# A change to a kernel

A Trainium2 kernel in Tile for eight cores. Each change is traced through the code before it is run; then its result is given, and at the end why.

## The inputs

From the reference program:

~~~python
D_MODEL = 1024
BATCH = 1
SEQ = 512
DEPTH = 1
CHUNK = 64
HEAD_DIM = 64
A_HEADS = 16
A_KV_HEADS = 2
WINDOW = 128
WIN_CHUNKS = -(-WINDOW // CHUNK)
BAND = WIN_CHUNKS * CHUNK
B_HEADS = 16
KV_RANK = 128
IDX_HEADS = 8
IDX_DIM = 64
TOPK_MAX = 256
Q_BLOCK = 128
N_GROUPS = 4
EXPERTS_PER_GROUP = 8
EXPERT_FF = 256
TOP_K_EXPERTS = 2
ALPHA = (2.0 * DEPTH) ** 0.25
BETA = (8.0 * DEPTH) ** -0.25
LN_EPS = 1e-5
RMS_EPS = 1e-6
A_Q_COLS = A_HEADS * HEAD_DIM
A_KV_COLS = A_KV_HEADS * HEAD_DIM
B_Q_COLS = B_HEADS * HEAD_DIM
IDX_Q_COLS = IDX_HEADS * IDX_DIM
SPLIT_SIZES = (A_Q_COLS, A_KV_COLS, A_KV_COLS, B_Q_COLS, KV_RANK, IDX_Q_COLS, IDX_DIM, IDX_HEADS, D_MODEL, D_MODEL)
IN_COLS = sum(SPLIT_SIZES)
V_A_START = A_Q_COLS + A_KV_COLS
V_A_END = V_A_START + A_KV_COLS
kernel_name = "hybrid_swa_dsa_hmoe_block"
_drawn_inputs = setup_float32
def setup_float32(seed: int = 0) -> dict:
    key = jax.random.key(0)
    ks = jax.random.split(key, 20)
    f32 = jnp.float32
    L = DEPTH
    nrm = lambda k, shape, scale: jax.random.normal(k, shape, f32) * scale
    x = jax.random.normal(ks[0], (BATCH, SEQ, D_MODEL), f32)
    w_in = nrm(ks[1], (L, D_MODEL, IN_COLS), D_MODEL ** -0.5)
    w_in = w_in.at[:, :, V_A_START:V_A_END].multiply(BETA)
    return {
        "x": x,
        "w_in": w_in,
        "a_sinks": nrm(ks[2], (L, A_HEADS), 0.5),
        "kv_norm_g": 1.0 + nrm(ks[3], (L, KV_RANK), 0.02),
        "w_uk": nrm(ks[4], (L, KV_RANK, HEAD_DIM), KV_RANK ** -0.5),
        "w_uv": nrm(ks[5], (L, KV_RANK, HEAD_DIM), BETA * KV_RANK ** -0.5),
        "w_branch_a": nrm(ks[6], (L, A_Q_COLS, D_MODEL), A_Q_COLS ** -0.5),
        "w_branch_b": nrm(ks[7], (L, B_Q_COLS, D_MODEL), B_Q_COLS ** -0.5),
        "w_out": nrm(ks[8], (L, D_MODEL, D_MODEL), BETA * D_MODEL ** -0.5),
        "ln1_g": 1.0 + nrm(ks[9], (L, D_MODEL), 0.02),
        "ln1_b": nrm(ks[10], (L, D_MODEL), 0.02),
        "router_group_w": nrm(ks[11], (L, D_MODEL, N_GROUPS), D_MODEL ** -0.5),
        "router_group_b": nrm(ks[12], (L, N_GROUPS), 0.01),
        "router_expert_w": nrm(ks[13], (L, D_MODEL, N_GROUPS, EXPERTS_PER_GROUP), D_MODEL ** -0.5),
        "router_expert_b": nrm(ks[14], (L, N_GROUPS, EXPERTS_PER_GROUP), 0.01),
        "w_gate": nrm(ks[15], (L, N_GROUPS, EXPERTS_PER_GROUP, D_MODEL, EXPERT_FF), D_MODEL ** -0.5),
        "w_up": nrm(ks[16], (L, N_GROUPS, EXPERTS_PER_GROUP, D_MODEL, EXPERT_FF), D_MODEL ** -0.5),
        "w_down": nrm(ks[17], (L, N_GROUPS, EXPERTS_PER_GROUP, EXPERT_FF, D_MODEL), BETA * EXPERT_FF ** -0.5),
        "ln2_g": 1.0 + nrm(ks[18], (L, D_MODEL), 0.02),
        "ln2_b": nrm(ks[19], (L, D_MODEL), 0.02),
    }
def setup_float32(seed=0):
    import zlib
    import numpy as np
    out = dict(_drawn_inputs(seed))
    spreads = {}
    factors = {'a_sinks': 23.016,
     'kv_norm_g': 8.0,
     'router_group_b': 7.249,
     'router_expert_b': 21.327,
     'ln2_g': 8.472,
     'ln2_b': 8.283}
    for name, (base, spread) in spreads.items():
        noise = np.random.default_rng([zlib.crc32(name.encode()), seed]).standard_normal(out[name].shape)
        drawn = base * np.exp(spread * noise) if base else spread * noise
        out[name] = __import__('jax').numpy.asarray(drawn.astype(out[name].dtype))
    for name, factor in factors.items():
        out[name] = (out[name] * factor).astype(out[name].dtype)
    return out
def setup_inputs():
    return {k: jnp.asarray(v).astype(jnp.bfloat16) for k, v in setup_float32(0).items()}
~~~

## The kernel

This version passes the check below.

~~~python
import numpy as np
import ml_dtypes
from concourse import mybir
import concourse.bass as bass
BF = mybir.dt.bfloat16
F32 = mybir.dt.float32
ALU = mybir.AluOpType
ACTF = mybir.ActivationFunctionType
AX = mybir.AxisListType
G8 = [list(range(8))]
ALPHA = 2.0 ** 0.25
BIG = -1e30
TINY = 2.0 ** -100
LN_EPS = 1e-5
RMS_EPS = 1e-6
SLOT0 = np.array([-1536, -1024, 512, 1024])
def input_shard_spec():
    e = ("core_a", "core_b", "hbm")
    return {
        "w_gate": (None, None, e, None, None),
        "w_up": (None, None, e, None, None),
        "w_down": (None, None, e, None, None),
    }
def _consts():
    bf = ml_dtypes.bfloat16
    slopes = 2.0 ** (-8.0 * np.arange(1, 17) / 16.0)
    shi = slopes.astype(bf).astype(np.float64)
    slo = slopes - shi
    s = np.arange(512)
    tk = s // 64 * 64 + s % 8 * 8 + s // 8 % 8
    first, early, late = {"ident": np.eye(128)}, {}, {}
    early["ones"] = np.ones((128, 128))
    wm = np.zeros((128, 3, 64))
    ex = np.zeros((128, 128))
    for hp in range(2):
        for c2 in range(2):
            for h4 in range(4):
                for i in range(8):
                    p = hp * 64 + c2 * 32 + h4 * 8 + i
                    ex[64 + h4 * 2 + hp, p] = 1.0
                    for j in range(1, 4):
                        wm[p, j - 1, (2 * j + c2) * 8 + i] = 1.0
    early["wmask"] = wm.reshape(128, 192)
    early["wexp"] = ex
    al = np.zeros((128, 64))
    ar = np.zeros((128, 512))
    for c in range(8):
        al[c, c * 8:(c + 1) * 8] = 1.0
        ar[c] = np.where(s // 64 > c, BIG, 0.0)
    al[8:10] = 1.0
    ar[8] = -(tk // 8) * 8 * TINY
    ar[9] = -(tk % 8 + 1) * TINY
    early["adml"] = al
    early["admr"] = ar
    tri = np.zeros((128, 128))
    for m in range(128):
        tri[: m % 64, m] = 1.0
    tri[64:] = 0
    late["tri"] = tri
    sd = np.zeros((128, 8, 128))
    q = np.arange(64)[:, None]
    j = np.arange(128)[None, :]
    for c in range(8):
        sd[:64, c] = np.abs(q - j + 64)
    sd[64, 0, :64] = BIG
    late["swad"] = sd.reshape(128, 1024)
    late["offs"] = np.tile(SLOT0[np.arange(32) % 4], (128, 1))
    cm = np.zeros((128, 2, 8))
    rows = np.zeros((3, 128, 16, 8))
    for p in range(128):
        cm[p, p // 64, (p % 64) // 8] = 1.0
        for hp in range(2):
            for R in range(8):
                rows[0, p, hp * 8 + R, p % 8] = 1.0
                rows[1, p, hp * 8 + R, p % 8] = -shi[2 * R + hp]
                rows[2, p, hp * 8 + R, p % 8] = -slo[2 * R + hp]
    late["cm"] = cm.reshape(128, 16)
    for n in range(3):
        late["row%d" % n] = rows[n].reshape(128, 128)
    offs, blobs = {}, []
    for which, parts in enumerate((first, early, late)):
        cols = 0
        for k, v in parts.items():
            offs[k] = (which, cols, v.shape[1])
            cols += v.shape[1]
        blobs.append(np.concatenate(list(parts.values()), axis=1).astype(bf))
    pc = np.zeros((8, 128, 256 + 16 + 512))
    for r in range(8):
        for hh in range(2):
            for qq in range(64):
                pc[r, qq, hh * 64 + qq] = -shi[2 * r + hh]
                pc[r, qq, 128 + hh * 64 + qq] = -slo[2 * r + hh]
            pc[r, hh * 64:(hh + 1) * 64, 256 + 2 * r + hh] = 1.0
        pc[r, 64, 0:128] = 1.0
        for c in range(8):
            for i in range(8):
                d = np.abs(c * 64 + i * 8 + r - tk)
                pc[r, c * 8 + i, 272:] = d - d % 2
                pc[r, 64 + c * 8 + i, 272:] = d % 2
    fb = np.zeros((128, 384), np.float32)
    for k in range(128):
        fb[k, k % 64] = 1.0 / 1024
        fb[k, 64 + k % 64] = 1.0 / 1024
    for m in range(128):
        fb[(m + 64) % 128, 128 + m] = 1.0
        fb[m, 256 + m] = 1.0
    io = np.tile((SLOT0[np.arange(256) // 64] + np.arange(256) % 64)[None], (128, 1)).astype(np.float16)
    return blobs, offs, pc.astype(bf), fb, io
def kernel(tc, ins, outs):
    nc = tc.nc
    V, A, P, T, SP = nc.vector, nc.scalar, nc.gpsimd, nc.tensor, nc.sync
    out = outs[0]
    blobs, off, pc_np, fb_np, io_np = _consts()
    blob_d = [nc.inline_tensor(b, name="kc_blob%d" % n) for n, b in enumerate(blobs)]
    pc_d = nc.inline_tensor(pc_np, name="kc_percore")
    fb_d = nc.inline_tensor(fb_np, name="kc_f32")
    io_d = nc.inline_tensor(io_np, name="kc_iota")
    sb_cm = tc.tile_pool(name="sb", bufs=1)
    ps_cm = tc.psum_pool(name="ps", bufs=1)
    sb = sb_cm.__enter__()
    ps = ps_cm.__enter__()
    E = mybir.EngineType
    ms = tc.manual_schedule(engines={E.PE, E.DVE, E.Activation, E.SP})
    ms.__enter__()
    def st(shape, dt, name, tag=None, bufs=1):
        if tag is None:
            return sb.tile(shape, dt, name=name)
        return sb.tile(shape, dt, name=name, tag=tag, bufs=bufs)
    def pt(name, tag, shape=(128, 512), dt=F32, bufs=None):
        return ps.tile(list(shape), dt, name=name, tag=tag, bufs={"a": 3, "d": 5}[tag])
    def mm(o, l, r, start=True, stop=True, **kw):
        return T.matmul(o, lhsT=l, rhs=r, start=start, stop=stop, **kw)
    def exchange(dst, src, stream, **kw):
        with tc.collective(replica_groups=G8, shared_outs=[dst], sems=1, stream=stream) as cc:
            (r,) = cc.sems
            inc = cc.remote_dma_broadcast_einops(dst, src, remote_sem=r, **kw)
            cc.wait_inc(r, inc, acquire=[dst])
    A2A = "R p S f -> S p R f"
    x = ins["x"][0]
    w_in = ins["w_in"][0].rearrange("(k p) n -> p k n", p=128)
    xv = x.rearrange("(t s) d -> s t d", s=8)
    cmn = [st([128, b.shape[1]], BF, "cmn%d" % n) for n, b in enumerate(blobs)]
    A.dma_start(out=cmn[0][:], in_=blob_d[0][:, :])
    pa = A.partition_id()
    xo = st([64, 1024], BF, "xo")
    A.dma_start(out=xo[:], in_=xv[bass.ds(pa, 1), :, :])
    A.dma_start(out=cmn[1][:], in_=blob_d[1][:, :])
    gp = pa // 4
    def C(name, rows=slice(0, 128)):
        which, o, n = off[name]
        return cmn[which][rows, o:o + n]
    w7 = st([128, 8, 712], BF, "w7", "t_w7")
    for k in range(0, 8, 2):
        SP.dma_start(out=w7[:, k:k + 2, :], in_=w_in[:, k:k + 2, 2304:3016])
    gcol = st([128, 1], BF, "gcol")
    SP.dma_start(out=gcol[:], in_=ins["kv_norm_g"][0:1, :].rearrange("o p -> p o"))
    pid = SP.partition_id()
    xn = st([128, 4, 1024], BF, "xn", "t_xn")
    for t in range(4):
        SP.dma_start(out=xn[:, t, :], in_=x[t * 128:(t + 1) * 128, :])
    wqab = st([128, 2, 8, 128], BF, "wqab", "t_wq")
    wqa, wqb = wqab[:, 0], wqab[:, 1]
    held = SP.dma_start(out=wqb, in_=w_in[:, :, bass.ds(pid * 128 + 1280, 128)])
    SP.dma_start(out=wqa, in_=w_in[:, :, bass.ds(pid * 128, 128)])
    wkv = st([128, 8, 256], BF, "wkv", "t_wkv")
    SP.dma_start(out=wkv[:], in_=w_in[:, :, 1024:1280])
    SP.dma_start(out=cmn[2][:], in_=blob_d[2][:, :])
    pcs = st([128, 784], BF, "pcs")
    SP.dma_start(out=pcs[:], in_=pc_d[bass.ds(pid, 1), :, :])
    DI = pcs[:, 272:784]
    sk16 = st([128, 16], BF, "sk16")
    SP.dma_start(out=sk16[:], in_=ins["a_sinks"][0:1, :].partition_broadcast(128))
    fb = st([128, 384], F32, "fb")
    SP.dma_start(out=fb[:], in_=fb_d[:, :])
    wuk = st([128, 2, 64], BF, "wuk")
    SP.dma_start(out=wuk[:, 0, :], in_=ins["w_uk"][0])
    SP.dma_start(out=wuk[:, 1, :], in_=ins["w_uk"][0])
    wuv = st([128, 64], BF, "wuv")
    SP.dma_start(out=wuv[:], in_=ins["w_uv"][0])
    wga = st([128, 8, 128], BF, "wga")
    SP.dma_start(out=wga[:], in_=w_in[:, :, bass.ds(pid * 128 + 3016, 128)])
    wgb = st([128, 8, 128], BF, "wgb")
    SP.dma_start(out=wgb[:], in_=w_in[:, :, bass.ds(pid * 128 + 4040, 128)])
    Wa = st([128, 8, 1024], BF, "Wa", "t_Wa")
    Wb = st([128, 8, 1024], BF, "Wb", "t_Wb")
    Wo = st([128, 8, 1024], BF, "Wo", "t_Wo")
    big = []
    def load(o, i):
        d = SP.dma_start(out=o, in_=i)
        big.append(d)
        if len(big) > 4:
            tc.add_manual_dep(d.ins, big[-5].ins.name, mybir.DependencyInfo(mybir.DependencyClass.Sync, mybir.DependencyReason.DATA),
                              reason="short queue of loads ahead of the exchanges")
    for W, nm in ((Wa, "w_branch_a"), (Wo, "w_out"), (Wb, "w_branch_b")):
        v = ins[nm][0].rearrange("(k p) n -> p k n", p=128)
        for k in range(8):
            load(W[:, k, :], v[:, k, :])
    xr = st([128, 512], BF, "xr")
    lnt = {}
    for h in range(2):
        SP.dma_start(out=xr[h * 64:(h + 1) * 64, :], in_=xv[bass.ds(pid, 1), :, h * 512:(h + 1) * 512])
    for nm in ("ln1_g", "ln1_b", "ln2_g", "ln2_b"):
        lnt[nm] = st([128, 512], BF, nm)
        for h in range(2):
            SP.dma_start(out=lnt[nm][h * 64:(h + 1) * 64, :],
                         in_=ins[nm][0:1, h * 512:(h + 1) * 512].partition_broadcast(64))
    wr = st([128, 8, 36], BF, "wr")
    SP.dma_start(out=wr[:, :, 0:4], in_=ins["router_group_w"][0].rearrange("(k p) g -> p k g", p=128))
    SP.dma_start(out=wr[:, :, 4:36], in_=ins["router_expert_w"][0].rearrange("(k p) g e -> p k (g e)", p=128))
    lbk = st([128, 8], BF, "lbk")
    SP.dma_start(out=lbk[:], in_=ins["ln1_b"][0:1, :].rearrange("o (k p) -> p (o k)", p=128))
    iot = st([128, 256], mybir.dt.float16, "iot")
    SP.dma_start(out=iot[:], in_=io_d[:, :])
    rb = st([128, 36], BF, "rb")
    SP.dma_start(out=rb[:, 0:4], in_=ins["router_group_b"][0:1, :].partition_broadcast(128))
    SP.dma_start(out=rb[:, 4:36], in_=ins["router_expert_b"][0:1].rearrange("o g e -> o (g e)").partition_broadcast(128))
    eps = st([128, 2], F32, "eps")
    P.memset(eps[:, 0:1], RMS_EPS)
    P.memset(eps[:, 1:2], LN_EPS)
    cap = st([128, 1], F32, "cap")
    P.memset(cap[:], -64.0)
    zt = st([128, 512], BF, "zt")
    V.memset(zt[:], 0.0)
    def keep_warm(n):
        p_w = pt("p_w", "a")
        for _ in range(n):
            mm(p_w[:], zt[:, 0:128], zt[:])
    keep_warm(22)
    p_xo = pt("p_xo", "d", (128, 8, 64), BF)
    for k in range(8):
        T.transpose(p_xo[:, k, :], xo[:, k * 128:(k + 1) * 128], C("ident", slice(0, 64))[:, 0:64])
    xoT = st([128, 8, 64], BF, "xoT")
    keep_warm(3)
    V.tensor_copy(out=xoT[:], in_=p_xo[:])
    warm = st([128, 1], F32, "warm")
    A.activation(out=warm[:], in_=eps[:, 0:1], func=ACTF.Sqrt)
    p_pr = pt("p_pr", "d")
    for k in range(8):
        xk, s1 = xoT[:, k, :], (k == 7)
        mm(p_pr[:, 0:64], w7[:, k, 576:704], xk, k == 0, s1, skip_group_check=True)
        mm(p_pr[0:72, 64:128], w7[:, k, 640:712], xk, False, s1, skip_group_check=True)
        for h in range(4):
            mm(p_pr[:, 128 + h * 64:192 + h * 64], w7[:, k, 128 + h * 128:256 + h * 128], xk, False, s1, skip_group_check=True)
        mm(p_pr[:, 384:448], w7[:, k, 0:128], xk, False, s1, skip_group_check=True)
    def lo_part(o, src, hi):
        return V.tensor_tensor(out=o, in0=src, in1=hi, op=ALU.subtract)
    ki_s = st([128, 2, 64], BF, "ki_s")
    V.tensor_copy(out=ki_s[64:128, 0, :], in_=p_pr[64:128, 0:64])
    A.copy(out=ki_s[0:64, 0, :], in_=p_pr[0:64, 64:128])
    lo_part(ki_s[64:128, 1, :], p_pr[64:128, 0:64], ki_s[64:128, 0, :])
    k_done = lo_part(ki_s[0:64, 1, :], p_pr[0:64, 64:128], ki_s[0:64, 0, :])
    tc.add_manual_dep(held.ins, k_done.ins.name, mybir.DependencyInfo(mybir.DependencyClass.Sync, mybir.DependencyReason.DATA),
                      reason="the keys' exchange goes ahead of the weight loads")
    ki = st([128, 8, 2, 64], BF, "ki")
    exchange(ki[:].rearrange("p r a f -> p r (a f)"), ki_s[:].rearrange("p a f -> p (a f)"), "ki", repeat="R p f -> S p R f")
    whl = st([128, 2, 64], BF, "whl")
    A.copy(out=whl[64:72, 0, :], in_=p_pr[64:72, 64:128])
    lo_part(whl[64:72, 1, :], p_pr[64:72, 64:128], whl[64:72, 0, :])
    sq = st([128, 64], BF, "sq")
    A.activation(out=sq[:], in_=p_pr[:, 384:448], func=ACTF.Square)
    qs = st([128, 2, 8, 4, 8], BF, "qs")
    qsv = [qs[:, a].rearrange("p c h i -> p h c i") for a in range(2)]
    qp = p_pr[:, 128:384].rearrange("p (h c i) -> p h c i", h=4, c=8)
    A.copy(out=qsv[0], in_=qp)
    p_pw = pt("p_pw", "d", (128, 4, 64))
    mm(p_pw[:, 0:2, :], C("wexp", slice(64, 72)), whl[64:72])
    mm(p_pw[:, 2, :], C("ones"), sq[:])
    for h4 in range(4):
        lo_part(qsv[1][:, h4], qp[:, h4], qsv[0][:, h4])
    W3 = st([128, 2, 3, 64], BF, "W3")
    for a in range(2):
        V.tensor_tensor(out=W3[:, a], in0=p_pw[:, a, :].unsqueeze(1).broadcast_to([128, 3, 64]),
                        in1=C("wmask").rearrange("p (j t) -> p j t", j=3), op=ALU.mult)
    xT = st([128, 8, 512], BF, "xT", "t_xT")
    def x_transpose(t):
        p_x = pt("p_x%d" % t, "a", (128, 8, 128), BF)
        for k in range(8):
            T.transpose(p_x[:, k, :], xn[:, t, k * 128:(k + 1) * 128], C("ident"))
        if t >= 2:
            A.copy(out=xT[:, :, t * 128:(t + 1) * 128], in_=p_x[:])
        else:
            V.tensor_copy(out=xT[:, :, t * 128:(t + 1) * 128], in_=p_x[:])
    x_transpose(0)
    x_transpose(1)
    kiv = ki[:].rearrange("p r a (c i) -> p a c r i", c=8)
    rel = []
    p_sh = pt("p_sh", "a", (128, 256))
    al = C("adml", slice(0, 10))
    ar = C("admr", slice(0, 10))
    for half in range(2):
        mm(p_sh[half * 64:(half + 1) * 64, :], al, ar[:, half * 256:(half + 1) * 256], True, False, skip_group_check=True)
    for j in (3, 2, 1):
        n = (2 * j + 2) * 64
        pj = pt("p_ix%d" % j, "d")
        for ix, (a, b) in enumerate(((0, 0), (0, 1), (1, 0))):
            for hp in range(2):
                h0 = hp * 64
                mm(pj[h0:h0 + 64, 0:n], qs[h0:h0 + 64, a, 2 * j:2 * j + 2], kiv[h0:h0 + 64, b, 0:2 * j + 2], ix == 0, ix == 2)
        rj = st([128, 2, n], BF, "rel%d" % j)
        A.activation(out=rj[:, 0, :], in_=pj[:, 0:n], func=ACTF.Relu)
        V.scalar_tensor_tensor(out=rj[:, 1, :], in0=pj[:, 0:n], scalar=0.0, in1=rj[:, 0, :], op0=ALU.max, op1=ALU.subtract)
        rel.append((j, n, rj))
    rs = st([128, 64], F32, "rs")
    A.activation(out=rs[:], in_=p_pw[:, 2, :], func=ACTF.Sqrt, scale=1.0 / 128, bias=eps[:, 0:1])
    A.activation(out=warm[:], in_=eps[:, 0:1], func=ACTF.Exp)
    x_transpose(2)
    x_transpose(3)
    for a, b in ((0, 0), (1, 0), (0, 1)):
        for j, n, rj in rel:
            for half in range(2):
                lo, hi = half * 256, min(n, half * 256 + 256)
                if hi > lo:
                    mm(p_sh[half * 64:(half + 1) * 64, 0:hi - lo], W3[:, a, j - 1, :], rj[:, b, lo:hi], False,
                       b == 1 and (j == 1 or (half == 1 and j == 2)), skip_group_check=True)
    mx = st([128, 129], F32, "mx")
    V.memset(mx[:, 0:1], 1e30)
    cur = st([128, 256], F32, "cur")
    def topk(lo, hi, fill=()):
        fill = list(fill)
        for it in range(lo, hi):
            src = p_sh if it == 0 else cur
            m8 = mx[:, 1 + it * 8:9 + it * 8]
            V.max(out=m8, in_=src[:])
            if fill:
                fill.pop(0)()
            if it < 15:
                V.match_replace(out=cur[:], in_to_replace=m8, in_values=src[:], imm_value=-3e38)
                if fill:
                    fill.pop(0)()
        for f in fill:
            f()
    topk(0, 2)
    V.reciprocal(out=rs[:], in_=rs[:])
    c_s = st([128, 64], BF, "c_s")
    V.scalar_tensor_tensor(out=c_s[:], in0=p_pr[:, 384:448], scalar=gcol[:, 0:1], in1=rs[:], op0=ALU.mult, op1=ALU.mult)
    cT = st([128, 8, 64], BF, "cT")
    exchange(cT[:], c_s[:], "ckv", repeat="R p f -> S p R f")
    wk = st([128, 8, 2, 64], BF, "wk")
    def proj(w, name, tag="a"):
        p = pt(name, tag)
        for k in range(8):
            mm(p[:], w[:, k], xT[:, k, :], k == 0, k == 7)
        return p
    perm = lambda tl: tl.rearrange("p s (c i) -> p c s i", c=8)
    nat = lambda p: p.rearrange("p (c i s) -> p c s i", c=8, s=8)
    for d in range(2):
        A.copy(out=wk[:, :, d, :], in_=wkv[:, :, bass.ds(gp * 64 + d * 128, 64)])
    p_qb = proj(wqb, "p_qb")
    qb_s = st([128, 8, 64], BF, "qb_s")
    A.activation(out=perm(qb_s[:]), in_=nat(p_qb[:]), func=ACTF.Copy, scale=0.125)
    qb = st([128, 8, 64], BF, "qb")
    exchange(qb[:], qb_s[:], "qb", rearrange=A2A)
    dst4 = [st([128, 8, 128], BF, "dst%d" % n) for n in range(4)]
    cmv = C("cm").rearrange("p (a c) -> p a c", a=2)
    for tl, row, ca in ((dst4[0], "row1", (0, 1)), (dst4[1], "row2", (0,)), (dst4[2], "row0", (0,)), (dst4[3], "row0", (1,))):
        if len(ca) == 2:
            for a in range(2):
                h0 = a * 64
                P.tensor_tensor(out=tl[h0:h0 + 64], in0=cmv[h0:h0 + 64, a, :].unsqueeze(2).broadcast_to([64, 8, 128]),
                                in1=C(row, slice(h0, h0 + 64)).unsqueeze(1).broadcast_to([64, 8, 128]), op=ALU.mult)
        else:
            P.tensor_tensor(out=tl[:], in0=cmv[:, ca[0], :].unsqueeze(2).broadcast_to([128, 8, 128]),
                            in1=C(row).unsqueeze(1).broadcast_to([128, 8, 128]), op=ALU.mult)
    dsh, dslo, dsm0, dsm1 = dst4
    p_ka = proj(wk, "p_ka")
    ka = st([128, 576], BF, "ka")
    P.memset(ka[:, 0:64], 0.0)
    A.copy(out=ka[0:64, 64:576], in_=p_ka[0:64, :])
    place = {7: (0, 0), 6: (1, 0), 5: (2, 0), 1: (2, 384), 4: (3, 0), 2: (3, 320), 3: (4, 0), 0: (4, 256)}
    p_d = []
    def dsl(c):
        b, o = place[c]
        return p_d[b][:, o:o + (c + 1) * 64]
    order = [7, 6, 5, 1, 4, 2, 3, 0]
    def d_dist(cs, banks):
        for b in banks:
            p_d.append(pt("p_d%d" % b, "d"))
        for c in cs:
            n = (c + 1) * 64
            mm(dsl(c), dsh[:, c, :], DI[:, 0:n], place[c][1] == 0, False, skip_group_check=True)
            mm(dsl(c), dslo[0:64, c, :], DI[0:64, 0:n], False, False, skip_group_check=True)
    def d_qk(cs):
        for c in cs:
            for hp in range(2):
                h0 = hp * 64
                mm(dsl(c)[h0:h0 + 64, :], qbp[h0:h0 + 64, c, :], kT[h0:h0 + 64, 0:(c + 1) * 64],
                   False, False, skip_group_check=True)
    p_s = [pt("p_s%d" % b, "d", (128, 4, 128)) for b in range(2)]
    swad = C("swad", slice(0, 65)).rearrange("p (c j) -> p c j", c=8)
    for b in range(2):
        mm(p_s[b][:], pcs[0:65, 0:128], swad[:, b * 4:(b + 1) * 4, :], True, False, skip_group_check=True)
        mm(p_s[b][:], pcs[0:64, 128:256], swad[0:64, b * 4:(b + 1) * 4, :], False, False, skip_group_check=True)
    p_kd = pt("p_kd", "d")
    mm(p_kd[64:128, :], C("ident", slice(0, 64))[:, 0:64], ka[0:64, 64:576])
    A.copy(out=ka[64:128, 64:576], in_=p_kd[64:128, :])
    vT = st([128, 576], BF, "vT")
    P.memset(vT[64:128, 0:64], 0.0)
    A.copy(out=vT[64:128, 64:576], in_=p_ka[64:128, :])
    p_qa = proj(wqa, "p_qa")
    qa = st([128, 512], BF, "qa")
    A.activation(out=qa[:], in_=p_qa[:], func=ACTF.Copy, scale=0.125)
    for c in range(8):
        for hh in range(2):
            h0 = hh * 64
            mm(p_s[c // 4][h0:h0 + 64, c % 4, :], qa[h0:h0 + 64, c * 64:(c + 1) * 64],
               ka[h0:h0 + 64, c * 64:c * 64 + 128], False, True, skip_group_check=True)
    p_va = pt("p_va", "a", (128, 8, 64), BF)
    for c in range(8):
        T.transpose(p_va[:, c, :], vT[64:128, c * 64:c * 64 + 128], C("ident", slice(64, 128))[:, 64:128])
    va = st([128, 8, 64], BF, "va")
    A.copy(out=va[:], in_=p_va[:])
    cN = st([128, 512], BF, "cN")
    A.copy(out=cN[:].rearrange("p (c r i) -> p r c i", c=8, r=8), in_=cT[:].rearrange("p r (c i) -> p r c i", c=8))
    d_dist([7, 6, 5, 1], range(3))
    topk(2, 10)
    sinkc = st([128, 1], F32, "sinkc")
    skm = st([128, 16], F32, "skm")
    V.tensor_tensor(out=skm[:], in0=sk16[:], in1=pcs[:, 256:272], op=ALU.mult)
    V.tensor_reduce(out=sinkc[:], in_=skm[:], axis=AX.X, op=ALU.add)
    nm = st([128, 8], F32, "nm")
    for b in range(2):
        V.tensor_reduce(out=nm[:, b * 4:(b + 1) * 4], in_=p_s[b][:], axis=AX.X, op=ALU.max)
    V.tensor_scalar(out=nm[:], in0=nm[:], scalar1=sinkc[:, 0:1], scalar2=-1.0, op0=ALU.max, op1=ALU.mult)
    es = st([128, 8], F32, "es")
    A.activation(out=es[:], in_=nm[:], func=ACTF.Exp, bias=sinkc[:, 0:1])
    pw = st([128, 8, 128], BF, "pw")
    sm = st([128, 8], F32, "sm")
    for c in range(8):
        A.activation(out=pw[:, c, :], in_=p_s[c // 4][:, c % 4, :], func=ACTF.Exp, bias=nm[:, c:c + 1],
                     accum_out=sm[:, c:c + 1])
    p_k = pt("p_k", "a")
    mm(p_k[:], wuk[:], cN[:])
    kT = st([128, 512], BF, "kT")
    A.copy(out=kT[:], in_=p_k[:])
    p_v = pt("p_v", "a", (128, 4, 64))
    for b in range(4):
        mm(p_v[:, b, :], cN[:, b * 128:(b + 1) * 128], wuv[:])
    vv = st([128, 4, 64], BF, "vv")
    A.copy(out=vv[:], in_=p_v[:])
    qbp = st([128, 8, 64], BF, "qbp")
    A.copy(out=qbp[:].rearrange("p c (r i) -> p c r i", r=8), in_=qb[:].rearrange("p r (c i) -> p c r i", c=8))
    d_qk([7, 6, 5, 1])
    topk(10, 13)
    pwn = st([128, 8, 128], BF, "pwn")
    def wnorm(cs):
        for c in cs:
            V.tensor_scalar(out=pwn[:, c, :], in0=pw[:, c, :], scalar1=sm[:, c:c + 1], scalar2=None, op0=ALU.mult)
    gt_s = [st([128, 8, 64], BF, "gt_s%d" % gi) for gi in range(2)]
    gt = [st([128, 8, 64], BF, "gt%d" % gi) for gi in range(2)]
    p_g = {}
    def gate(gi, ks):
        if gi not in p_g:
            p_g[gi] = pt("p_g%d" % gi, "a")
        for k in ks:
            mm(p_g[gi][:], (wga, wgb)[gi][:, k], xT[:, k, :], k == 0, k == 7)
    def gate_send(gi):
        A.activation(out=perm(gt_s[gi][:]), in_=nat(p_g[gi][:]), func=ACTF.Tanh, scale=0.5)
        exchange(gt[gi][:], gt_s[gi][:], "gt%d" % gi, rearrange=A2A)
    pwT = st([128, 8, 128], BF, "pwT")
    oa_s = st([128, 8, 64], BF, "oa_s")
    oa = st([128, 8, 64], BF, "oa")
    p_t = pt("p_pt", "a", (128, 8, 128), BF)
    def w_tr():
        for c in range(8):
            T.transpose(p_t[:, c, :], pwn[:, c, :], C("ident"))
    def w_pv():
        p_oa = pt("p_oa", "a")
        for c in range(8):
            for hh in range(2):
                mm(p_oa[hh * 64:(hh + 1) * 64, c * 64:(c + 1) * 64], va[:, c, :], pwT[:, c, hh * 64:(hh + 1) * 64])
        A.copy(out=perm(oa_s[:]), in_=nat(p_oa[:]))
        exchange(oa[:], oa_s[:], "oa", rearrange=A2A)
    V.tensor_tensor(out=sm[:], in0=sm[:], in1=es[:], op=ALU.add)
    V.reciprocal(out=sm[:], in_=sm[:])
    topk(13, 16, [lambda c=c: wnorm((c,)) for c in range(8)])
    gate(0, range(8))
    gate_send(0)
    w_tr()
    A.copy(out=pwT[:], in_=p_t[:])
    w_pv()
    p_b = pt("p_b", "a")
    mm(p_b[:, 0:129], fb[:, 128:256], mx[:])
    d_dist([4, 2, 3, 0], range(3, 5))
    d_qk([4, 2, 3, 0])
    mn = st([128, 129], F32, "mn")
    V.tensor_tensor(out=mn[:], in0=mx[:], in1=p_b[:, 128::-1], op=ALU.min)
    thr = st([128, 1], F32, "thr")
    V.tensor_reduce(out=thr[:], in_=mn[:], axis=AX.X, op=ALU.max)
    V.tensor_scalar(out=thr[:], in0=thr[:], scalar1=-1e29, scalar2=None, op0=ALU.max)
    MK = st([128, 256], BF, "MK")
    V.tensor_scalar(out=MK[:], in0=p_sh[:], scalar1=thr[:, 0:1], scalar2=BIG, op0=ALU.is_lt, op1=ALU.mult)
    ax = st([128, 512], F32, "ax")
    P.tensor_scalar(out=ax[:], in0=xr[:], scalar1=ALPHA, scalar2=None, op0=ALU.mult)
    for c in order:
        n = (c + 1) * 64
        for half in range(2):
            lo, hi = half * 256, min(n, half * 256 + 256)
            if hi > lo:
                mm(dsl(c)[:, lo:hi], (dsm0, dsm1)[half][:, c, :], MK[:, 0:hi - lo],
                   False, hi == n, skip_group_check=True)
    def branch(W, o, ps_tiles, ns):
        per = 8 // len(ps_tiles)
        for n in ns:
            for k in range(8):
                mm(ps_tiles[n // per][:, n % per, :], W[:, k, n * 128:(n + 1) * 128], o[:, k, :], k == 0, k == 7)
    nmd = st([128, 8], F32, "nmd")
    smd = st([128, 8], F32, "smd")
    p_ob = pt("p_ob", "a")
    pes, pns, pTs, ptt = {}, {}, {}, {}
    def d_max(c):
        V.tensor_reduce(out=nmd[:, c:c + 1], in_=dsl(c), axis=AX.X, op=ALU.max, negate=True)
    def d_exp(c):
        n = (c + 1) * 64
        pes[c] = sb.tile([128, 512], BF, name="pe", tag="pe", bufs=2)
        A.activation(out=pes[c][:, 0:n], in_=dsl(c), func=ACTF.Exp, bias=nmd[:, c:c + 1], accum_out=smd[:, c:c + 1])
    def d_norm(c):
        n = (c + 1) * 64
        V.reciprocal(out=smd[:, c:c + 1], in_=smd[:, c:c + 1])
        pns[c] = sb.tile([128, 512], BF, name="pn", tag="pn", bufs=2)
        V.tensor_scalar(out=pns[c][:, 0:n], in0=pes[c][:, 0:n], scalar1=smd[:, c:c + 1], scalar2=None, op0=ALU.mult)
    def d_tr(c):
        n = (c + 1) * 64
        ptt[c] = pt("p_tt", "a", (128, 4, 128), BF)
        for b in range((n + 127) // 128):
            w = min(128, n - b * 128)
            T.transpose(ptt[c][0:w, b, :], pns[c][:, b * 128:b * 128 + w], C("ident"))
    def d_copy(c, act):
        n = (c + 1) * 64
        pTs[c] = sb.tile([128, 4, 128], BF, name="pT", tag="pT", bufs=2)
        full = n // 128
        parts = [(slice(0, 128), slice(0, full))] if full else []
        if n % 128:
            parts.append((slice(0, 64), slice(full, full + 1)))
        for p0, b0 in parts:
            if act:
                A.copy(out=pTs[c][p0, b0, :], in_=ptt[c][p0, b0, :])
            else:
                V.tensor_copy(out=pTs[c][p0, b0, :], in_=ptt[c][p0, b0, :])
    def d_pv(c):
        n = (c + 1) * 64
        nb = (n + 127) // 128
        for b in range(nb):
            w = min(128, n - b * 128)
            for hp in range(2):
                mm(p_ob[hp * 64:(hp + 1) * 64, c * 64:(c + 1) * 64], vv[0:w, b, :], pTs[c][0:w, b, hp * 64:(hp + 1) * 64],
                   b == 0, b == nb - 1, skip_group_check=True)
    seq = [7, 6, 5, 4, 3, 2, 1, 0]
    on_act = {5, 3, 1}
    ob = st([128, 8, 64], BF, "ob")
    obv = p_ob[:].rearrange("p (c r i) -> p c r i", c=8, r=8)
    mA = st([128, 8, 64], BF, "mA")
    def wout(m, ks, first, last):
        for k in ks:
            for a in range(2):
                mm(p_y[a * 64:(a + 1) * 64, :], m[:, k, :], Wo[:, k, a * 512:(a + 1) * 512], first and k == 0, last and k == 7,
                   skip_group_check=True)
    p_A = []
    for n in range(len(seq) + 3):
        if n < 8:
            d_max(seq[n])
            d_exp(seq[n])
        if 1 <= n < 9:
            d_norm(seq[n - 1])
            d_tr(seq[n - 1])
        if 2 <= n < 10:
            d_copy(seq[n - 2], seq[n - 2] in on_act)
        if n >= 3:
            d_pv(seq[n - 3])
        if n == 2:
            p_A = [pt("p_A", "a", (128, 8, 64))]
        if 2 <= n < 6:
            branch(Wa, oa, p_A, range(2 * n - 4, 2 * n - 2))
        if n == 6:
            V.scalar_tensor_tensor(out=mA[:], in0=gt[0][:], scalar=1.0, in1=p_A[0][:], op0=ALU.add, op1=ALU.mult)
            gate(1, range(0, 3))
        if n == 7:
            gate(1, range(3, 8))
        if n == 9:
            gate_send(1)
        if n in (8, 9, 10):
            if n == 8:
                p_y = pt("p_y", "a")
            wout(mA, {8: range(0, 2), 9: range(2, 5), 10: range(5, 8)}[n], True, False)
        if n == 8:
            A.copy(out=perm(ob[:])[:, 4:8], in_=obv[:, 4:8])
    A.copy(out=perm(ob[:])[:, 0:4], in_=obv[:, 0:4])
    A.activation(out=warm[:], in_=smd[:, 0:1], func=ACTF.Sqrt)
    p_B = [pt("p_B%d" % b, "d", (128, 4, 64)) for b in range(2)]
    mB = st([128, 8, 64], BF, "mB")
    branch(Wb, ob, p_B, range(8))
    for b in range(2):
        V.scalar_tensor_tensor(out=mB[:, b * 4:(b + 1) * 4], in0=gt[1][:, b * 4:(b + 1) * 4], scalar=1.0,
                               in1=p_B[b][:], op0=ALU.add, op1=ALU.mult)
    p_cb = pt("p_cb", "a")
    for k in range(8):
        mm(p_cb[:, 0:36], lbk[:, k:k + 1].broadcast_to([128, 128]), wr[:, k, :], k == 0, k == 7)
    rc = st([128, 36], F32, "rc")
    V.tensor_tensor(out=rc[:], in0=p_cb[:, 0:36], in1=rb[:], op=ALU.add)
    wout(mB, range(8), False, True)
    keep_warm(3)
    wgu = {}
    for j in range(2):
        wgu[0, j] = st([128, 2, 8, 256], BF, "wg%d" % j, ("t_w7", "t_wg")[j])
        wgu[1, j] = st([128, 2, 8, 256], BF, "wu%d" % j, ("t_xn", "t_xT")[j])
        for W, nm_ in ((wgu[0, j], "w_gate"), (wgu[1, j], "w_up")):
            for gg in range(2):
                v = ins[nm_][0, 2 * j + gg, 0].rearrange("(k p) f -> p k f", p=128)
                for k in range(0, 8, 4):
                    load(W[:, gg, k:k + 4, :], v[:, k:k + 4, :])
    wd = st([128, 4, 2, 1024], BF, "wd", "t_Wa")
    for g in range(4):
        v = ins["w_down"][0, g, 0].rearrange("(m p) d -> p m d", p=128)
        for m in range(2):
            load(wd[:, g, m, :], v[:, m, :])
    pair = fb[:, 0:128]
    idf = fb[:, 256:384]
    def ln_stats(v, me, nm):
        jk = st([128, 512], BF, nm + "jk", "t_jk")
        A.activation(out=jk[:], in_=v, func=ACTF.Square, accum_out=me[:, 1:2])
        p_m = pt(nm + "p_m", "a")
        mm(p_m[:, 0:2], pair, me[:])
        if nm == "l1":
            keep_warm(3)
        mu = st([128, 2], F32, nm + "mu")
        V.tensor_copy(out=mu[:], in_=p_m[:, 0:2])
        var = st([128, 1], F32, nm + "var")
        V.scalar_tensor_tensor(out=var[:], in0=mu[:, 0:1], scalar=mu[:, 0:1], in1=mu[:, 1:2],
                               op0=ALU.mult, op1=ALU.subtract)
        A.activation(out=var[:], in_=var[:], func=ACTF.Sqrt, scale=-1.0, bias=eps[:, 1:2])
        return mu, var
    v1 = st([128, 512], F32, "v1", "t_v")
    me1 = st([128, 2], F32, "me1")
    V.scalar_tensor_tensor(out=v1[:], in0=p_y[:], scalar=0.5, in1=ax[:], op0=ALU.mult, op1=ALU.add, accum_out=me1[:, 0:1])
    mu1, r1 = ln_stats(v1[:], me1, "l1")
    A.activation(out=warm[:], in_=r1[:], func=ACTF.Exp)
    t1f = st([128, 512], F32, "t1f", "t_lt")
    V.scalar_tensor_tensor(out=t1f[:], in0=v1[:], scalar=mu1[:, 0:1], in1=lnt["ln1_g"][:], op0=ALU.subtract, op1=ALU.mult)
    V.reciprocal(out=r1[:], in_=r1[:])
    p_tT = pt("p_tT", "d", (128, 4, 128))
    for b in range(4):
        T.transpose(p_tT[:, b, :], t1f[:, b * 128:(b + 1) * 128], idf)
    keep_warm(3)
    tT = st([128, 2, 4, 128], BF, "tT")
    A.copy(out=tT[:, 0], in_=p_tT[:])
    lo_part(tT[:, 1], p_tT[:], tT[:, 0])
    h = st([128, 512], BF, "h")
    V.scalar_tensor_tensor(out=h[:], in0=t1f[:], scalar=r1[:, 0:1], in1=lnt["ln1_b"][:], op0=ALU.mult, op1=ALU.add)
    hall = st([128, 8, 512], BF, "hall", "t_hall")
    exchange(hall[:], h[:], "h", repeat="R p f -> S p R f")
    p_r = pt("p_r", "d")
    for k in range(8):
        for part in range(2):
            for d in range(2):
                mm(p_r[d * 64:(d + 1) * 64, 0:36], tT[:, part, k % 4, (k // 4) * 64:(k // 4) * 64 + 64], wr[:, k, :],
                   k == 0 and part == 0, k == 7 and part == 1, skip_group_check=True)
    keep_warm(9)
    lg = st([128, 36], F32, "lg")
    V.scalar_tensor_tensor(out=lg[:], in0=p_r[:, 0:36], scalar=r1[:, 0:1], in1=rc[:], op0=ALU.mult, op1=ALU.add)
    ngm = st([128, 1], F32, "ngm")
    V.tensor_reduce(out=ngm[:], in_=lg[:, 0:4], axis=AX.X, op=ALU.max, negate=True)
    eg = st([128, 4], F32, "eg")
    sg = st([128, 1], F32, "sg")
    A.activation(out=eg[:], in_=lg[:, 0:4], func=ACTF.Exp, bias=ngm[:, 0:1], accum_out=sg[:])
    oh = st([128, 4], F32, "oh")
    V.tensor_scalar(out=oh[:], in0=lg[:, 0:4], scalar1=ngm[:, 0:1], scalar2=0.0, op0=ALU.add, op1=ALU.is_lt)
    el = st([128, 4, 8], F32, "el")
    V.scalar_tensor_tensor(out=el[:], in0=oh[:].unsqueeze(2).broadcast_to([128, 4, 8]), scalar=BIG,
                           in1=lg[:, 4:36].rearrange("p (g e) -> p g e", g=4), op0=ALU.mult, op1=ALU.add)
    t8 = st([128, 8], F32, "t8")
    V.max(out=t8[:], in_=el[:].rearrange("p g e -> p (g e)"))
    em = st([128, 32], F32, "em")
    V.tensor_scalar(out=em[:], in0=el[:].rearrange("p g e -> p (g e)"), scalar1=t8[:, 0:1], scalar2=None, op0=ALU.subtract)
    ex = st([128, 32], F32, "ex")
    A.activation(out=ex[:], in_=em[:], func=ACTF.Exp)
    we = st([128, 4, 8], F32, "we")
    s2 = st([128, 1], F32, "s2")
    V.scalar_tensor_tensor(out=we[:].rearrange("p g e -> p (g e)"), in0=el[:].rearrange("p g e -> p (g e)"), scalar=t8[:, 1:2],
                           in1=ex[:], op0=ALU.is_ge, op1=ALU.mult, accum_out=s2[:])
    V.tensor_tensor(out=s2[:], in0=s2[:], in1=sg[:], op=ALU.mult)
    V.reciprocal(out=s2[:], in_=s2[:])
    cw_s = st([128, 8, 4], BF, "cw_s")
    V.tensor_scalar(out=cw_s[:].rearrange("p e g -> p g e"), in0=we[:], scalar1=s2[:, 0:1], scalar2=None, op0=ALU.mult)
    cw = st([128, 8, 4], BF, "cw")
    exchange(cw[:], cw_s[:], "cw", rearrange=A2A)
    sel = st([128, 8, 4], BF, "sel")
    V.tensor_scalar(out=sel[:], in0=cw[:], scalar1=0.0, scalar2=None, op0=ALU.is_gt)
    p_rk = pt("p_rk", "d", (128, 8, 4))
    mm(p_rk[:], C("ones", slice(0, 1)), C("offs", slice(0, 1)).rearrange("p (r g) -> p r g", g=4), True, False, skip_group_check=True)
    mm(p_rk[:], C("tri", slice(0, 64)), sel[0:64], False, False, skip_group_check=True)
    for R in range(7):
        mm(p_rk[:, R + 1:8, :], C("ones", slice(0, 64)), sel[0:64, R:R + 1, :].broadcast_to([64, 7 - R, 4]),
           False, R == 6, skip_group_check=True)
    p_cn = pt("p_cn", "a")
    for R in range(8):
        mm(p_cn[:, 0:4], C("ones", slice(0, 64)), sel[0:64, R, :], R == 0, R == 7)
    ov4 = st([128, 4], F32, "ov4")
    ovf = st([128, 1], F32, "ovf")
    A.activation(out=ov4[:], in_=p_cn[:, 0:4], func=ACTF.Relu, bias=cap[:, 0:1], accum_out=ovf[:])
    wt = st([128, 8], BF, "wt")
    with nc.allow_low_precision("each token has one nonzero term"):
        V.tensor_reduce(out=wt[:], in_=cw[:], axis=AX.X, op=ALU.add)
    pg = st([128, 8, 4], F32, "pg")
    V.tensor_tensor(out=pg[:], in0=p_rk[:], in1=sel[:], op=ALU.mult)
    pos = st([128, 8], F32, "pos")
    V.tensor_reduce(out=pos[:], in_=pg[:], axis=AX.X, op=ALU.add)
    PR = st([128, 8, 256], BF, "PR", "t_wq")
    xg = st([128, 8, 256], BF, "xg", "t_wkv")
    Sm = st([128, 2, 512], BF, "Sm")
    ws = st([128, 2], F32, "ws")
    hTm = st([128, 2, 256], BF, "hTm")
    def gather(slots, spare, PR, xg, then=None):
        for R in range(8):
            eng = spare if R == 7 else V
            eng.tensor_scalar(out=PR[:, R, :], in0=iot[:], scalar1=slots[:, R:R + 1], scalar2=None, op0=ALU.is_equal)
        p_xt = [pt("p_xt%d" % b, "d", (128, 2, 256)) for b in range(4)]
        for b2 in range(2):
            for b in (2 * b2, 2 * b2 + 1):
                for R in range(8):
                    for a in range(2):
                        mm(p_xt[a * 2 + b2][:, b % 2, :], hall[a * 64:(a + 1) * 64, R, b * 128:(b + 1) * 128],
                           PR[a * 64:(a + 1) * 64, R, :], R == 0, R == 7, skip_group_check=True)
            if b2 == 0 and then:
                then()
            A.copy(out=xg[:, b2 * 2:b2 * 2 + 2, :], in_=p_xt[b2][:])
            V.tensor_copy(out=xg[:, 4 + b2 * 2:6 + b2 * 2, :], in_=p_xt[2 + b2][:])
    def slot_weights(PR, ws, Sm):
        p_ws = pt("p_ws", "a")
        for j in range(2):
            for R in range(8):
                mm(p_ws[:, j:j + 1], PR[0:64, R, j * 128:(j + 1) * 128], wt[0:64, R:R + 1], R == 0, R == 7)
        p_st = pt("p_st", "a", (128, 2, 512), BF)
        for j in range(2):
            for R in range(8):
                T.transpose(p_st[:, j, R * 64:(R + 1) * 64], PR[0:64, R, j * 128:(j + 1) * 128], C("ident", slice(0, 64))[:, 0:64])
        V.tensor_scalar(out=ws[:], in0=p_ws[:, 0:2], scalar1=0.5, scalar2=None, op0=ALU.mult)
        V.tensor_copy(out=Sm[:], in_=p_st[:])
    def gate_up(xg, hTm):
        for j in range(2):
            p_hg = pt("p_hg", "d", (128, 2, 128))
            p_hu = pt("p_hu", "d", (128, 2, 128))
            for wi, p in ((0, p_hg), (1, p_hu)):
                for gg in range(2):
                    g = 2 * j + gg
                    for m in range(2):
                        for ik, k in enumerate((0, 1, 4, 5, 2, 3, 6, 7)):
                            mm(p[:, m, gg * 64:(gg + 1) * 64], wgu[wi, j][:, gg, k, m * 128:(m + 1) * 128],
                               xg[:, k, g * 64:(g + 1) * 64], ik == 0, ik == 7)
            tg = sb.tile([128, 2, 128], F32, name="tg", tag="tg", bufs=2)
            A.activation(out=tg[:], in_=p_hg[:], func=ACTF.Tanh, scale=0.5)
            qg = sb.tile([128, 2, 128], F32, name="qg", tag="qg", bufs=2)
            V.scalar_tensor_tensor(out=qg[:], in0=tg[:], scalar=1.0, in1=p_hg[:], op0=ALU.add, op1=ALU.mult)
            V.tensor_tensor(out=hTm[:, :, j * 128:(j + 1) * 128], in0=qg[:], in1=p_hu[:], op=ALU.mult)
    def down(hTm, ws, yb):
        for j in range(2):
            for a in range(2):
                p_yd = pt("p_yd", "a")
                for m in range(2):
                    for gg in range(2):
                        g = 2 * j + gg
                        mm(p_yd[gg * 64:(gg + 1) * 64, :], hTm[:, m, g * 64:(g + 1) * 64],
                           wd[:, g, m, a * 512:(a + 1) * 512], m == 0, m == 1)
                o = yb[:, j, a * 512:(a + 1) * 512]
                if a == 0:
                    A.activation(out=o, in_=p_yd[:], func=ACTF.Copy, scale=ws[:, j:j + 1])
                else:
                    V.tensor_scalar(out=o, in0=p_yd[:], scalar1=ws[:, j:j + 1], scalar2=None, op0=ALU.mult)
    def scatter(q, store, yb, Sm):
        for S2 in range(4):
            p_sc = pt("p_sc", "d", (128, 2, 256))
            for S in (2 * S2, 2 * S2 + 1):
                for j in range(2):
                    for a in range(2):
                        mm(p_sc[a * 64:(a + 1) * 64, S % 2, :], Sm[:, j, S * 64:(S + 1) * 64],
                           yb[:, j, a * 512 + q * 256:a * 512 + q * 256 + 256], j == 0 and S % 2 == 0, j == 1, skip_group_check=True)
            store(S2, p_sc)
    over = []
    def load_over():
        over.append(nc.values_load(ovf[0:1, 0:1].bitcast(mybir.dt.int32)) > 0)
    gather(pos, P, PR, xg, load_over)
    spill = [st([128, 8192], BF, "spill%d" % n, tag) for n, tag in enumerate(("t_Wb", "t_Wo"))]
    ysx = spill[0][:, 0:4096].rearrange("p (q s f) -> p q s f", q=2, s=8)
    ybx = spill[0][:, 4096:6144].rearrange("p (j f) -> p j f", j=2)
    PRx = spill[0][:, 6144:8192].rearrange("p (r s) -> p r s", r=8)
    xgx = spill[1][:, 0:2048].rearrange("p (k s) -> p k s", k=8)
    Smx = spill[1][:, 2048:3072].rearrange("p (j t) -> p j t", j=2)
    hTmx = spill[1][:, 3072:3584].rearrange("p (m s) -> p m s", m=2)
    wsx = st([128, 2], F32, "wsx")
    with tc.If(over[0]):
        pos2 = st([128, 8], F32, "pos2")
        V.tensor_copy(out=pos2[:], in_=pos[:])
        V.memset(spill[0][:, 0:4096], 0.0)
        with tc.For_i(0, 7, 1):
            V.tensor_scalar(out=pos2[:], in0=pos2[:], scalar1=-64.0, scalar2=None, op0=ALU.add)
            gather(pos2, V, PRx, xgx)
            slot_weights(PRx, wsx, Smx)
            gate_up(xgx, hTmx)
            down(hTmx, wsx, ybx)
            for q in range(2):
                def add(S2, p, q=q):
                    o = ysx[:, q, 2 * S2:2 * S2 + 2, :]
                    V.tensor_tensor(out=o, in0=o, in1=p[:], op=ALU.add)
                scatter(q, add, ybx, Smx)
    yb = st([128, 2, 1024], BF, "yb", "t_w7")
    slot_weights(PR, ws, Sm)
    gate_up(xg, hTm)
    down(hTm, ws, yb)
    ysb = st([128, 2, 8, 256], BF, "ysrc", "t_wg")
    yrv = st([128, 2, 8, 256], BF, "yrv", "t_hall")
    p_z = pt("p_z", "a")
    for q in range(2):
        def keep(S2, p, q=q):
            o = ysb[:, q, 2 * S2:2 * S2 + 2, :]
            if S2 % 2 == 0:
                A.copy(out=o, in_=p[:])
            else:
                V.tensor_copy(out=o, in_=p[:])
        scatter(q, keep, yb, Sm)
        with tc.If(over[0]):
            V.tensor_tensor(out=ysb[:, q], in0=ysb[:, q], in1=ysx[:, q], op=ALU.add)
        exchange(yrv[:, q], ysb[:, q], "rs%d" % q, rearrange=A2A)
    A.activation(out=warm[:], in_=ws[:, 0:1], func=ACTF.Sqrt)
    for q in range(2):
        for R in range(8):
            mm(p_z[:, q * 256:(q + 1) * 256], C("ident"), yrv[:, q, R, :], R == 0, R == 7)
    v2 = st([128, 512], F32, "v2", "t_v")
    me2 = st([128, 2], F32, "me2")
    V.scalar_tensor_tensor(out=v2[:], in0=h[:], scalar=ALPHA, in1=p_z[:], op0=ALU.mult, op1=ALU.add, accum_out=me2[:, 0:1])
    mu2, r2 = ln_stats(v2[:], me2, "l2")
    t2f = st([128, 512], F32, "t2f", "t_lt")
    V.scalar_tensor_tensor(out=t2f[:], in0=v2[:], scalar=mu2[:, 0:1], in1=lnt["ln2_g"][:], op0=ALU.subtract, op1=ALU.mult)
    V.reciprocal(out=r2[:], in_=r2[:])
    ho = st([128, 2, 256], BF, "ho")
    fin = st([128, 2, 8, 256], BF, "fin", "t_hall")
    ov = out[0].rearrange("(t s) (a q f) -> a q t s f", s=8, a=2, q=2)
    for q in range(2):
        cs = slice(q * 256, q * 256 + 256)
        V.scalar_tensor_tensor(out=ho[:, q], in0=t2f[:, cs], scalar=r2[:, 0:1], in1=lnt["ln2_b"][:, cs], op0=ALU.mult, op1=ALU.add)
        exchange(fin[:, q], ho[:, q], "fin%d" % q, repeat="R p f -> S p R f")
        for a in range(2):
            (SP, A)[a].dma_start(out=ov[a, q], in_=fin[a * 64:(a + 1) * 64, q])
    ms.__exit__(None, None, None)
    ps_cm.__exit__(None, None, None)
    sb_cm.__exit__(None, None, None)
class _null:
    def __enter__(self):
        return self
    def __exit__(self, *a):
        return False
~~~

## The check

Each version is built for the chip and then run in the instruction-level simulator with its race detector on. The run must end, and the outputs must be finite and agree with the reference within bounds. A version can fail by a data race, a semaphore race, a deadlock, NaN or inf, wrong values, a read of memory that it has not written, or a refusal by the build. The simulator fills memory that was never written with NaN and refuses most reads of bytes that still belong to an earlier tile. Tile gives a tile its slot at its first write; tiles of one tag take their slots in the order in which the code first writes them, while other ready work may be reordered; a deadlock over slots is found when the kernel is built. The race detector takes semaphore waits and drains, with what follows from them, as order. Queue order serves between TensorE's matmuls and transposes, except in the row-tile case below; on another engine it does not order a compute instruction's write after an earlier compute instruction's read, whatever the distance. It also counts as data races, when nothing orders them, two engines on one PSUM bank and 32-partition quadrant, reads included; two matmuls from different row tiles of one tiling mode into one bank and quadrant; and two Pool instructions in which different Q7 cores both read or both write the same 16 partitions, the cores being counted from each operand's start partition. A wait on an engine's compute instruction covers its earlier compute instructions. Most reads of SBUF or PSUM bytes last written under another tensor's name are refused, padding included.

## Change 1, to the kernel above

~~~diff
--- before.py
+++ after.py
@@ -785,7 +785,21 @@
     Smx = spill[1][:, 2048:3072].rearrange("p (j t) -> p j t", j=2)
     hTmx = spill[1][:, 3072:3584].rearrange("p (m s) -> p m s", m=2)
     wsx = st([128, 2], F32, "wsx")
-    with tc.If(over[0]):
+    yb = st([128, 2, 1024], BF, "yb", "t_w7")
+    ysb = st([128, 2, 8, 256], BF, "ysrc", "t_wg")
+    def fits():
+        slot_weights(PR, ws, Sm)
+        gate_up(xg, hTm)
+        down(hTm, ws, yb)
+        for q in range(2):
+            def keep(S2, p, q=q):
+                o = ysb[:, q, 2 * S2:2 * S2 + 2, :]
+                if S2 % 2 == 0:
+                    A.copy(out=o, in_=p[:])
+                else:
+                    V.tensor_copy(out=o, in_=p[:])
+            scatter(q, keep, yb, Sm)
+    with tc.If(over[0], preferred_fallthrough_block=False) as cmp:
         pos2 = st([128, 8], F32, "pos2")
         V.tensor_copy(out=pos2[:], in_=pos[:])
         V.memset(spill[0][:, 0:4096], 0.0)
@@ -800,24 +814,14 @@
                     o = ysx[:, q, 2 * S2:2 * S2 + 2, :]
                     V.tensor_tensor(out=o, in0=o, in1=p[:], op=ALU.add)
                 scatter(q, add, ybx, Smx)
-    yb = st([128, 2, 1024], BF, "yb", "t_w7")
-    slot_weights(PR, ws, Sm)
-    gate_up(xg, hTm)
-    down(hTm, ws, yb)
-    ysb = st([128, 2, 8, 256], BF, "ysrc", "t_wg")
+        fits()
+        V.tensor_tensor(out=ysb[:], in0=ysb[:], in1=ysx, op=ALU.add)
+    with cmp.Else():
+        fits()
     yrv = st([128, 2, 8, 256], BF, "yrv", "t_hall")
+    for q in range(2):
+        exchange(yrv[:, q], ysb[:, q], "rs%d" % q, rearrange=A2A)
     p_z = pt("p_z", "a")
-    for q in range(2):
-        def keep(S2, p, q=q):
-            o = ysb[:, q, 2 * S2:2 * S2 + 2, :]
-            if S2 % 2 == 0:
-                A.copy(out=o, in_=p[:])
-            else:
-                V.tensor_copy(out=o, in_=p[:])
-        scatter(q, keep, yb, Sm)
-        with tc.If(over[0]):
-            V.tensor_tensor(out=ysb[:, q], in0=ysb[:, q], in1=ysx[:, q], op=ALU.add)
-        exchange(yrv[:, q], ysb[:, q], "rs%d" % q, rearrange=A2A)
     A.activation(out=warm[:], in_=ws[:, 0:1], func=ACTF.Sqrt)
     for q in range(2):
         for R in range(8):
~~~

### Trace

1. Hunks in order.
   - Hunk 1a: `yb` (tag `t_w7`, [128, 2, 1024] BF) and `ysb` (tag `t_wg`, [128, 2, 8, 256] BF) are now declared before the `If`. The `tile()` calls move; the shapes and tags stay.
   - Hunk 1b: a new function `fits()` holds `slot_weights`, `gate_up`, `down` and both `scatter` rounds. It touches `PR`, `xg`, `hTm`, `ws`, `Sm`, `yb`, `ysb`, `wgu`, `wd` and PSUM tags `a` and `d`.
   - Hunk 1c: the `If` gets `preferred_fallthrough_block=False` and the name `cmp`.
   - Hunk 2a: `fits()` plus one whole-tile add of `ysx` end the `If` body.
   - Hunk 2b: `with cmp.Else(): fits()`.
   - Hunk 2c: `yrv` (tag `t_hall`), then both exchanges `rs0` and `rs1`, then `p_z` (tag `a`) come after the branches, and the two small `If` blocks go.

2. Shapes of the new add. `ysx = spill[0][:, 0:4096].rearrange("p (q s f) -> p q s f", q=2, s=8)` gives [128, 2, 8, 256], since 2·8·256 = 4096. `ysb[:]` has the same shape. Both inputs are in SBUF, BF, from partition 0, on VectorE, and the output is exactly in0, element for element. The operands are legal.

3. Are the bytes of `ysx` written before the add? `V.memset(spill[0][:, 0:4096], 0.0)` writes them in the same `If` body, and the seven trips add into them. The add stands after the loop, inside the branch that wrote them. This closes.

4. Could one core skip an exchange that others join? `over[0]` comes from `ovf`, which is per core. The exchanges stand after `Else`, outside both bodies, so every core issues `rs0` and `rs1` once. Before, they also lay outside the small `If`. The streams and the one semaphore each are unchanged. `ysb` is written on either path: four `S2` trips for each q cover rows 0-1, 2-3, 4-5 and 6-7, thus all 8. This closes.

5. PSUM. `fits()` allocates `p_ws`, `p_st` (tag `a`), then `p_hg`, `p_hu` for j = 0 and 1 (tag `d`), four `p_yd` (tag `a`), and four `p_sc` for each q (tag `d`). Each is a fresh tile whose last reader lies in the same body. At trip S2 = 0, q = 0, `p_sc` takes the next of five `d` slots, and its reader `A.copy` precedes the end of the body; at S2 = 3, q = 1, likewise with `V.tensor_copy`. `p_z` was first written after the scatters anyway, by the `C("ident")` matmuls. No PSUM tile spans the two branches. This closes.

6. SBUF tags crossing the branches: who holds `t_w7` when `yb` is first written? The tag has `bufs=1`. Its tiles in order of first write:
   - `w7`, read by the early `p_pr` matmuls;
   - `wg0`, from `wgu[0, j] = st([128, 2, 8, 256], BF, "wg%d" % j, ("t_w7", "t_wg")[j])` with j = 0;
   - `yb`.
   
   So `yb` needs the single slot that `wg0` occupies. The slot becomes free once every accessor of `wg0` has been placed.

7. Accessors of `wg0`, in program order, after the change. `gate_up` reads `wgu[wi, j][:, gg, k, ...]`; with wi = 0 and j = 0 this is `wg0`.
   - Read 1: `gate_up(xgx, hTmx)` in the `For_i`, inside the `If`.
   - Read 2: `gate_up(xg, hTm)` in the first `fits()`, inside the `If`.
   - Read 3: `gate_up(xg, hTm)` in the second `fits()`, inside the `Else`.
   
   First write of `yb`: in the first `fits()`, inside the `If`, `down` with j = 0, a = 0: `A.activation(out=o, in_=p_yd[:], func=ACTF.Copy, scale=ws[:, j:j + 1])`, with `o` = `yb[:, 0, 0:512]`. This stands after read 2 and before read 3.

8. Can the first write of `yb` be delayed past read 3? It belongs to the `If` body, and an `If` body is scheduled as one discrete unit; the `Else` directly follows it. Read 3 belongs to the `Else`, so it can be placed only after the `If` body is complete. The `If` body cannot be complete until `yb`'s write has a slot. The slot waits for `wg0`'s release, and that release waits for read 3. The cycle is: `yb` write (`If`) → release of `wg0` → read 3 (`Else`) → end of `If` body → `yb` write. In the kernel before the change the last `gate_up(xg, hTm)` stood once, before `down(hTm, ws, yb)`, and all reads in the `If` came earlier still, so no read of `wg0` followed `yb`'s first write.

9. Does exclusivity of the branches release the slot? At run time one core executes only one of the bodies, so the bytes would never really clash. The release, however, depends on all recorded accessors of the tile, and read 3 is one of them; nothing printed splits a tile's lifetime by branch. Declaring `yb` earlier does not help either: the slot goes at the first write, not at the `tile()` call.

10. The same for `t_wg`: `wg1` (j = 1) is read by `gate_up` in the `Else`, while `ysb`, its successor under `bufs=1`, is first written in the `If` by `keep` with q = 0, S2 = 0: `A.copy(out=o, in_=p[:])`. A second cycle of the same kind stands there.

11. The remaining tags. `PR` (`t_wq`), `xg` (`t_wkv`), `wd` (`t_Wa`) and the spills (`t_Wb`, `t_Wo`) have no successor. `wu0` and `wu1` (`t_xn`, `t_xT`) have none either. `yrv` follows `hall` in `t_hall`; `hall` is read only by `gather`, in the `If` loop and before it, so `yrv` written after the branches finds it released. `tg` and `qg` (two buffers) are fresh in each body and consumed there. These close.

12. Weighing. Shapes, exchanges, PSUM and the spilled sum hold. What remains is the slot order: `yb` and `ysb` are first written in the `If`, while the weights they replace are still to be read in the `Else`. This would be met while the kernel is built, on every schedule and whatever the data, before any value is computed. The forecast is a deadlock over slots, first at `t_w7`. The one doubt is whether the builder treats the two exclusive bodies apart, which no printed line shows.

Verdict before the run: it deadlocks (chance of passing: 10 in 100).

### Result

The version deadlocked.

~~~text
concourse.bass_interp.DeadlockException: Deadlock detected!
Tile yb_1325 (needed by I-1889, InstActivation from kernel.py::764) is waiting for a slot of tag 't_w7' of pool 'sb' (bufs=1); all of that tag's slots are held by wg0_1058.
Tile p_yd_1902 (needed by I-1903, InstMatmult from kernel.py::132) is waiting for a slot of tag 'a' of pool 'ps' (bufs=3); all of that tag's slots are held by p_yd_1884, p_yd_1890, p_yd_1896.
If the tiles on a line above must be live at the same time, raise bufs= for their tag or give some of them another tag.
Core 0, ins I-1901, InstActivation from kernel.py::764 deadlocked waiting for instruction I-1889, InstActivation from kernel.py::764 to start in instruction I-1901
Core 0, ins I-1904, InstMatmult from kernel.py::132 deadlocked waiting for instruction I-1903, InstMatmult from kernel.py::132 to start in instruction I-1904
Core 0, ins I-1905, InstMatmult from kernel.py::132 deadlocked waiting for instruction I-1904, InstMatmult from kernel.py::132 to start in instruction I-1905
Core 0, ins I-1907, InstTensorScalarPtr from kernel.py::766 deadlocked waiting for instruction I-1905, InstMatmult from kernel.py::132 to complete in instruction I-1907
Core 0, ins I-1907, InstTensorScalarPtr from kernel.py::766 deadlocked waiting for instruction I-1906, InstMatmult from kernel.py::132 to complete in instruction I-1907
Core 0, ins I-1907, InstTensorScalarPtr from kernel.py::766 deadlocked waiting for instruction I-1895, InstTensorScalarPtr from kernel.py::766 to start in instruction I-1907
Core 0, ins I-1909, InstMatmult from kernel.py::132 deadlocked waiting for instructi
~~~

## Trying a fix

Steps 6 to 8 found this fault: `yb_1325`, first written by I-1889, waits for the `t_w7` slot of `wg0_1058`, which the `Else` still reads. The `p_yd_1902` line is its backlog. Step 10's `ysb` behind `wg1` is the same slip, mended here too.

~~~diff
--- before.py
+++ after.py
@@ -786,6 +786,6 @@
     hTmx = spill[1][:, 3072:3584].rearrange("p (m s) -> p m s", m=2)
     wsx = st([128, 2], F32, "wsx")
-    yb = st([128, 2, 1024], BF, "yb", "t_w7")
-    ysb = st([128, 2, 8, 256], BF, "ysrc", "t_wg")
+    yb = ybx
+    ysb = st([128, 2, 8, 256], BF, "ysrc")
     def fits():
         slot_weights(PR, ws, Sm)
~~~

`yb` becomes the view `ybx`, idle after the loop and disjoint from `ysx`; its tile gets the slot at the memset, behind `Wb`, which neither body reads. `ysb` has a slot of its own, so neither waits for gate weights. The new slot adds 8 KiB per partition: the printed tiles come to about 200,500 bytes before it, 208,700 after, against about 212,800. The remaining risks are that total and a fault behind the deadlock in the two-body order. Chance of passing: 77 in 100.

The patched version passed the check.

The run confirms that the cycle is gone on both tags, and that the new 8 KiB slot for `ysb` fits; the exact total of about 208,700 bytes is not confirmed. The patched version was not run on a chip. The patch cures the fault for the check: both bodies, the `Else` and the later exchanges stay. It gives up 8 KiB of SBUF per partition. Neither line was run alone. The code shows no other place to mend.

## Why change 1 failed

A tile's slot is released only after all its recorded accessors, whichever arm they stand in, and an `If` body is ordered as one unit before its `Else`. The rule comes from the message together with Tile's release rule. In the kernel before the change, the one last `gate_up(xg, hTm)` stood before `down(hTm, ws, yb)`, so no read of the old holder followed the new tile's first write.

On a chip. The build stops while the instructions are being ordered, so no program exists and nothing reaches a chip.

The trace in hindsight. Steps 6 to 9 decided it. The doubt of steps 9 and 12, whether exclusive arms are treated apart, is settled for `wg0`, which both arms read: its slot was not released between them. The second cycle in step 10, on `t_wg`, is not in the printed part of the message; it follows from the same code but was not run alone, and the patched version lacks it. Step 11 holds: the spills are the last holders of `t_Wb` and `t_Wo`, so no later tile waits for them. The count in step 2 holds as well.

To carry over. When a change puts code into both arms of an `If`/`Else`, check each tile first written in the first arm: if every slot of its tag is held by an earlier tile that the second arm still reads or writes, none becomes free for it. With `bufs=1` a single such holder is enough.
